# A change to a kernel

A Trainium2 kernel in Tile. Each change is traced through the code before it is run; then its result is given, and at the end why.

## The inputs

From the reference program:

~~~python
D_MODEL = 1024
BATCH = 1
SEQ = 256
DEPTH = 2
MLA_HEADS = 8
MLA_NOPE_DIM = 64
MLA_ROPE_DIM = 32
MLA_V_DIM = 64
MLA_Q_LORA = 256
MLA_KV_LORA = 128
ROPE_THETA = 10000.0
FOX_HEADS = 8
FOX_HEAD_DIM = 64
Q_BLOCK = 128
D_FF = 3584
N_EXPERTS = 8
TOP_K = 2
RMS_EPS = 1e-6
MLA_WIDTH = MLA_HEADS * MLA_V_DIM
FOX_WIDTH = FOX_HEADS * FOX_HEAD_DIM
MLA_QK_DIM = MLA_NOPE_DIM + MLA_ROPE_DIM
IN_WIDTHS = (MLA_Q_LORA, MLA_KV_LORA, MLA_ROPE_DIM, FOX_WIDTH, FOX_WIDTH, FOX_WIDTH, FOX_HEADS, D_MODEL, D_MODEL)
IN_COLS = sum(IN_WIDTHS)
N_DENSE = (DEPTH + 1) // 2
N_MOE = DEPTH // 2
kernel_name = "hybrid_mla_fox_gated_moe_adaln"
_drawn_inputs = setup_inputs
def setup_inputs(seed: int = 0) -> dict:
    key = jax.random.key(seed)
    ks = iter(jax.random.split(key, 40))
    def nrm(shape, scale):
        return jax.random.normal(next(ks), shape, jnp.float32) * scale
    def gain(shape):
        return 1.0 + nrm(shape, 0.02)
    x = nrm((BATCH, SEQ, D_MODEL), 1.0)
    c = nrm((BATCH, D_MODEL), 1.0)
    offsets = jax.random.randint(next(ks), (BATCH, 1), 0, 2048, dtype=jnp.int32)
    positions = offsets + jnp.arange(SEQ, dtype=jnp.int32)[None, :]
    return {
        "x": x,
        "c": c,
        "positions": positions,
        "ada_w": nrm((DEPTH, 2, D_MODEL, 3 * D_MODEL), 0.5 * D_MODEL ** -0.5),
        "ada_b": nrm((DEPTH, 2, 3 * D_MODEL), 0.02),
        "norm_mix_g": gain((DEPTH, D_MODEL)),
        "norm_ffn_g": gain((DEPTH, D_MODEL)),
        "w_in": nrm((DEPTH, D_MODEL, IN_COLS), D_MODEL ** -0.5),
        "b_forget": jax.random.uniform(next(ks), (DEPTH, FOX_HEADS), jnp.float32, 1.0, 4.0),
        "q_norm_g": gain((DEPTH, MLA_Q_LORA)),
        "w_uq": nrm((DEPTH, MLA_Q_LORA, MLA_HEADS * MLA_QK_DIM), MLA_Q_LORA ** -0.5),
        "kv_norm_g": gain((DEPTH, MLA_KV_LORA)),
        "w_ukv": nrm((DEPTH, MLA_KV_LORA, MLA_HEADS * (MLA_NOPE_DIM + MLA_V_DIM)), MLA_KV_LORA ** -0.5),
        "w_branch_mla": nrm((DEPTH, MLA_WIDTH, D_MODEL), MLA_WIDTH ** -0.5),
        "w_branch_fox": nrm((DEPTH, FOX_WIDTH, D_MODEL), FOX_WIDTH ** -0.5),
        "w_out": nrm((DEPTH, D_MODEL, D_MODEL), D_MODEL ** -0.5),
        "dense_w_gate": nrm((N_DENSE, D_MODEL, D_FF), D_MODEL ** -0.5),
        "dense_w_up": nrm((N_DENSE, D_MODEL, D_FF), D_MODEL ** -0.5),
        "dense_w_down": nrm((N_DENSE, D_FF, D_MODEL), D_FF ** -0.5),
        "moe_w_router": nrm((N_MOE, D_MODEL, N_EXPERTS), D_MODEL ** -0.5),
        "moe_w_gate": nrm((N_MOE, N_EXPERTS, D_MODEL, D_FF), D_MODEL ** -0.5),
        "moe_w_up": nrm((N_MOE, N_EXPERTS, D_MODEL, D_FF), D_MODEL ** -0.5),
        "moe_w_down": nrm((N_MOE, N_EXPERTS, D_FF, D_MODEL), D_FF ** -0.5),
        "final_norm_g": gain((D_MODEL,)),
    }
def setup_inputs(seed=0):
    import zlib
    import numpy as np
    out = dict(_drawn_inputs(seed))
    spreads = {}
    factors = {'norm_mix_g': 8.0,
     'norm_ffn_g': 3.563,
     'q_norm_g': 8.0,
     'kv_norm_g': 8.0,
     'final_norm_g': 2.908}
    for name, (base, spread) in spreads.items():
        noise = np.random.default_rng([zlib.crc32(name.encode()), seed]).standard_normal(out[name].shape)
        drawn = base * np.exp(spread * noise) if base else spread * noise
        out[name] = __import__('jax').numpy.asarray(drawn.astype(out[name].dtype))
    for name, factor in factors.items():
        out[name] = (out[name] * factor).astype(out[name].dtype)
    return out
~~~

## The kernel

This version passes the check below. Parts that the changes do not touch are left out, as marked.

~~~python
from contextlib import ExitStack, contextmanager
import concourse.bass as bass
import concourse.tile as tile
from concourse import mybir
from concourse._compat import with_exitstack
F32 = mybir.dt.float32
F32R = mybir.dt.float32r
BF16 = mybir.dt.bfloat16
I32 = mybir.dt.int32
AF = mybir.ActivationFunctionType
OP = mybir.AluOpType
AX = mybir.AxisListType
P = 128
D = 1024
KT = D // P
S = 256
NT = S // P
# ... lines 18 to 21 left out
NE = 8
# ... lines 23 to 36 left out
FA = 1
PLACES = [["c", 0, 1, 2, 4, 6], [8, 10]]
GK0 = 4
WD = 20
WB = 8
WC = 0
# ... lines 43 to 48 stand in the diff
        self.zero = zero
class Work:
    def __init__(self, fn):
        self.fn = fn
@with_exitstack
def trunk(
# ... lines 55 to 59 left out
    moe_w_router, moe_w_gate, moe_w_up, moe_w_down, final_norm_g,
    out,
):
    nc = tc.nc
    PSUM = bass.MemoryType.PSUM
    cst = ctx.enter_context(tc.tile_pool(name="cst", bufs=1))
    wp = ctx.enter_context(tc.tile_pool(name="wp", bufs=1))
    sm = ctx.enter_context(tc.tile_pool(name="sm", bufs=2))
    ps = ctx.enter_context(tc.tile_pool(name="ps", bufs=1, space=PSUM))
    dr = ctx.enter_context(tc.tile_pool(name="dr", bufs=1, space=bass.MemoryType.DRAM))
    def pA():
        return ps.tile([P, 512], F32, tag="A", name="pA", bufs=4)
    def pB():
        return ps.tile([P, 512], F32, tag="B", name="pB", bufs=4)
    mm = nc.tensor.matmul
    act = nc.scalar.activation
    stt = nc.vector.scalar_tensor_tensor
    tt = nc.vector.tensor_tensor
    ts = nc.vector.tensor_scalar
    ENG = mybir.EngineType
    NOSYNC = mybir.DependencyInfo(mybir.DependencyClass.NoSync, mybir.DependencyReason.DATA)
    @contextmanager
    def in_order(*engines):
        had = {i.name for i in nc.cur_bb.bb.instructions}
        yield
        last = {}
        for i in nc.cur_bb.bb.instructions:
            if i.name in had or i.engine not in engines:
                continue
            if i.engine in last:
                tc.add_manual_dep(i, last[i.engine].name, NOSYNC, reason="in_order")
            last[i.engine] = i
    def bcast_rows(ap, n):
        return bass.AP(tensor=ap.tensor, offset=ap.offset, ap=[[0, P]] + [list(d) for d in ap.ap][-n:])
    class Stream:
        def __init__(self):
            self.chunks = []
            self.items = []
            self.nd = 0
            self.ni = 0
            self.out = []
            self.popped = 0
            self.deferred = []
            self.slots = [(wp, "raw", RAW_BUFS)] * RAW_BUFS
# ... lines 104 to 112 stand in the diff
            if self.nd >= len(self.chunks):
                return
            ch = self.chunks[self.nd]
            self.nd += 1
            ch["once"] = once is not None
            pool, tag, bufs = once or self.slots[self.turn % len(self.slots)]
            self.turn += once is None
            t = pool.tile([P, 2048], F32, tag=tag, name="raw", bufs=bufs)
            ch["tile"] = t
            for dst, src in ch["loads"]:
                nc.sync.dma_start(dst(t), src)
        def prime(self):
            for n in range(RAW_BUFS):
                self.dma()
                if n == 0:
                    nc.sync.dma_start(posi, bcast_rows(positions[0], 1))
                if n == 1:
                    nc.sync.dma_start(prm2[0:4, :], q_norm_g.rearrange("l (b p) -> (l b) p", p=P))
                    nc.sync.dma_start(prm2[4:6, :], kv_norm_g)
# ... lines 132 to 141 stand in the diff
                    order.enter_context(tc.issue_after(ins))
                rest = self.step_()
            if after is not None:
                return rest
            with ExitStack() as order:
                for ins in self.gates:
                    order.enter_context(tc.issue_after(ins))
                rest()
        def step_(self):
            ch, it, last = self.items[self.ni]
            self.ni += 1
            raw = ch["tile"]
            if isinstance(it, Work):
                it.fn(raw)
            else:
                hi = wp.tile([P, 2048], F32R, tag="hi", name="hi", bufs=HL_BUFS)
                lo = wp.tile([P, 2048], F32R, tag="lo", name="lo", bufs=HL_BUFS)
# ... lines 159 to 164 left out
            def rest():
# ... lines 166 to 171 left out
        def run_deferred(self, force=False):
            rest = []
# ... lines 174 to 191 left out
        def pop(self):
            self.run_deferred()
            self.popped += 1
            while len(self.out) < self.popped + HL_BUFS - 1 and self.ni < len(self.items):
                self.step()
            return self.out[self.popped - 1]
    W = Stream()
    full = lambda n=2048: (lambda t: t[:, :n])
    grid = lambda n, k=KT, a=0, b=None: (
        lambda t: t[:, :k * n].rearrange("p (k f) -> p k f", f=n)[:, :, a:n if b is None else b])
    rows = lambda w: w.rearrange("(k p) f -> p k f", p=P)
    def chunk_ws(w, a, n=256):
        W.chunk([(grid(n, w.shape[0] // P), rows(w[:, a:a + n]))], [Unit([(full(w.shape[0] // P * n),) * 2])])
    def chunk_wm(w, a):
        for h in range(2):
            W.chunk([(grid(512, 4), rows(w[512 * h:512 * h + 512, a:a + 512]))], [Unit([(full(),) * 2])])
# ... lines 208 to 213 stand in the diff
        raw_f = lambda t: t[:, KT * 160:KT * 168].rearrange("p (k f) -> p k f", f=8)
        dst = lambda a, b: grid(256, KT, a, b)
        parts = [(dst(0, 128), raw_a(0, 128)), (dst(128, 136), raw_f),
                 (dst(160, 176), raw_a(144, 160)), (dst(176, 192), raw_a(128, 144)),
                 (dst(192, 224), raw_a(128, 160)), (dst(224, 256), raw_a(128, 160))]
        W.chunk([(raw_a(0, 160), rows(w_in[l][:, 256:416])), (raw_f, rows(w_in[l][:, 1952:1960]))],
                [Unit(parts, zero=dst(136, 160))])
    def chunk_lora(l):
        raw_q = lambda a, b: (lambda t: t[:, :1536].rearrange("p (k h f) -> p k h f", k=2, h=H)[:, :, :, a:b])
        dst = lambda a, b: (lambda t: t[:].rearrange("p (k h f) -> p k h f", k=2, h=H)[:, :, :, a:b])
        W.chunk([(grid(768, 2), rows(w_uq[l]))],
                [Unit([(dst(0, 96), raw_q(0, 96)), (dst(96, 112), raw_q(80, 96)), (dst(112, 128), raw_q(64, 80))])])
        W.chunk([(full(1024), w_ukv[l])],
                [Unit([(lambda t, b=b: t[:, b * 512:b * 512 + 512].rearrange("p (h f) -> p h f", f=HD),
                        grid(P, H, b * HD, b * HD + HD)) for b in range(2)])])
    def chunk_ada(l, i, j, fn):
# ... lines 230 to 232 left out
    xp = ctx.enter_context(tc.tile_pool(name="xp", bufs=1))
    pre_cm = tc.tile_pool(name="pre", bufs=1, reuse_waits="tile")
# ... lines 235 to 238 left out
    prm = pre.tile([P, P], F32, tag="junk", name="prm", bufs=2)
    prm2 = pre.tile([P, P], F32, tag="junk", name="prm2", bufs=2)[0:6]
# ... lines 241 to 252 left out
    ident = cst.tile([P, P], F32, name="ident")
    ts(ident, jp, 0.0, None, op0=OP.is_equal)
# ... lines 255 to 274 left out
    gate_b = {}
    accs = {}
    def ada_acc(raw, h):
        w3 = grid(512, 4)(raw)
        if h == 0:
            accs[0] = sm.tile([P, 512], F32, tag="acc", name="acc")
        a = accs[0]
        for k in range(4):
            s_ = sc[:, 4 * h + k:4 * h + k + 1]
# ... lines 284 to 288 left out
    def ada_sum(p, a, start=True):
        for b in range(4):
            mm(p[:, b:b + 1], a[:, b * P:b * P + P], ones[:, 0:1], start=start and b == 0, stop=b == 3,
               skip_group_check=True)
# ... lines 293 to 304 left out
    def ada_first(l, i, j):
        def fn(raw, h):
            if h == 0:
                ada_acc(raw, h)
                return
            p = pA()
            w3 = grid(512, 4)(raw)
            for k in range(4):
                mm(p, sc[:, 4 + k:5 + k].to_broadcast([P, P]), w3[:, k, :], start=(k == 0), stop=False)
            mm(p, ones, accs[0], start=False, stop=True)
            cols = sm.tile([P, 4], F32, tag="cols", name="cols")
            for b in range(4):
                junk = pre.tile([P, P], F32, tag="junk", name="junk", bufs=2)
                stt(junk, p[:, b * P:b * P + P], 1.0, ident, op0=OP.mult, op1=OP.mult, accum_out=cols[:, b:b + 1])
            ada_take(l, i, j, cols)
        return fn
    def ada_fn(l, i, j):
        def fn(raw, h):
            a = ada_acc(raw, h)
            if h == 1:
                W.defer(2, lambda: ada_cols(l, i, j, a))
        return fn
    def ada_bcast_fn(l, i, j):
        def fn(raw, h):
            a = ada_acc(raw, h)
            def take(p):
                o = (j - 4) * 512
                tt(gate_b["g"][:, o:o + 512], p, gate_b["b"][:, o:o + 512], op=OP.add)
            if h == 1:
                W.hold(a, take, lambda p, a_: mm(p, ones, a_, start=True, stop=True))
# ... lines 335 to 337 left out
    for l in range(DEPTH):
        early = [(l, 0, 4), (l, 0, 5)]
        rest = [(l, 1, j) for j in (2, 3, 0, 1)]
# ... lines 341 to 369 left out
        if l == 0:
# ... lines 371 to 373 left out
            for i in range(14):
                chunk_ws(dense_w_gate[0], i * 256)
                chunk_ws(dense_w_up[0], i * 256)
                if extra and i >= FA:
                    e = extra.pop(0)
                    chunk_ada(*e, ada_fn(*e) if len(extra) > 1 else ada_bcast_fn(*e))
                if (i >= 2 and i % 2 == 0) or i == 13:
# ... lines 381 to 393 stand in the diff
    nc.vector.memset(sgn, 1.0)
    nc.vector.memset(sgn[64:80], -1.0)
    nc.vector.memset(sgn[96:112], -1.0)
    pt = pB()
    mm(pt[:, 0:2], invr[:].rearrange("o a b -> o (a b)"), ones[0:1, 0:2], start=True, stop=True)
    invc = pre.tile([P, 1], F32, name="invc")
    nc.vector.tensor_copy(invc, pt[:, 0:1])
    def rope_tables(pool):
        ang = pool.tile([P, S], F32, tag="yh0", name="ang")
        kk = pool.tile([P, S], F32, tag="yl0", name="kk")
        nc.vector.tensor_copy(kk, posi)
        ts(ang, kk, invc, None, op0=OP.mult)
        ts(kk, ang, 1.0 / TWO_PI, None, op0=OP.mult)
        ts(kk, kk, MAGIC, None, op0=OP.add)
        ts(kk, kk, -MAGIC, None, op0=OP.add)
        for cc in (C1, C2, C3):
            stt(ang, kk, -cc, ang, op0=OP.mult, op1=OP.add)
        ts(ang, ang, 3.1415925, -3.1415925, op0=OP.min, op1=OP.max)
        act(kk, ang, AF.Sin, scale=0.5)
        act(trig[:, 2, :], ang, AF.Sin)
        tt(kk, kk, kk, op=OP.mult)
# ... lines 415 to 427 left out
    sqr = wp.tile([P, 2048], F32R, tag="hi", name="hi", bufs=HL_BUFS)
# ... lines 429 to 432 left out
    hl_cm = tc.tile_pool(name="hl", bufs=1, reuse_waits="tile")
    hl = hl_cm.__enter__()
    class Sums:
# ... lines 436 to 439 left out
        def add(self, k):
            sq = sm.tile([P, S], F32, tag="sq", name="sq", bufs=3)
# ... lines 442 to 464 left out
    def norm_of(sums, between=None, cols=True, first=None):
        if first is None:
# ... lines 467 to 471 left out
            first = p[:, 0:4:2]
# ... lines 473 to 506 left out
        y = sm.tile([P, 512], F32, tag="acc", name="rmy")
# ... lines 508 to 516 left out
        _, r = norm_of(pss, W.late_pe) if isinstance(pss, Sums) else pss
# ... lines 518 to 535 left out
        mm(o, wh, xh, start=start, stop=False, **kw)
        mm(o, wh, xl, start=False, stop=False, **kw)
        mm(o, wl, xh, start=False, stop=stop, **kw)
    def wm3(o, wh, wl, xh, xl, start, stop):
        mm(o, xh, wh, start=start, stop=False)
        mm(o, xh, wl, start=False, stop=False)
        mm(o, xl, wh, start=False, stop=stop)
    def unit_ws(o, u, xh, xl, kts=KT, n=256, m0=0):
# ... lines 544 to 560 left out
    def mixer(l, pss, router=None):
        with tc.tile_pool(name=f"me{l}", bufs=1, reuse_waits="tile") as me, \
                tc.tile_pool(name=f"mx{l}", bufs=1, reuse_waits="tile") as mx, \
                tc.tile_pool(name=f"mw{l}", bufs=2, reuse_waits="tile") as mw:
# ... lines 565 to 656 left out
            yh = {b: mx.tile([P, 4, S], F32R, tag=f"yh{b}", name="yh") for b in range(2)}
            yl = {b: mx.tile([P, 4, S], F32R, tag=f"yl{b}", name="yl") for b in range(2)}
# ... lines 659 to 766 left out
            pss = Sums((6, 7))
# ... lines 768 to 778 left out
    def dense(pss):
        with tc.tile_pool(name="ff", bufs=2, reuse_waits="tile") as fp:
            hh, hL = modulate(0, 1, pss)
            yp = [pB() for _ in range(4)]
            def down(prev, u, first, last):
                ah, al = prev
                h3 = u[0][:].rearrange("p (a f) -> p a f", f=D)
                l3 = u[1][:].rearrange("p (a f) -> p a f", f=D)
                for a in range(2):
                    for m in range(KT):
                        o = yp[m // 2][:, (m % 2) * S:(m % 2) * S + S]
                        f = slice(m * P, m * P + P)
                        ws3(o, h3[:, a, f], l3[:, a, f], ah[:, a, :], al[:, a, :],
                            first and a == 0 and m % 2 == 0, last and a == 1 and m % 2 == 1, skip_group_check=True)
            q = []
            nd = 0
            for i in range(14):
                if i == 0:
                    pg, pu = two_ws(hh, hL)
                else:
                    pg, pu = pA(), pA()
                    unit_ws(pg, W.pop(), hh, hL)
                sl = fp.tile([P, 512], F32, tag="sl", name="sl")
# ... lines 802 to 805 left out
                ah = fp.tile([P, 2, S], F32R, tag="ah", name="ah", bufs=4)
                al = fp.tile([P, 2, S], F32R, tag="al", name="al", bufs=4)
# ... lines 808 to 816 left out
            for m in range(KT):
                stt(xT[:, m, :], yp[m // 2][:, (m % 2) * S:(m % 2) * S + S], mod[0][1][:, 16 + m:17 + m], xT[:, m, :],
                    op0=OP.mult, op1=OP.add)
                pss2.add(m)
            return pss2
    def moe(l, pss):
        with tc.tile_pool(name="rx", bufs=1, reuse_waits="tile") as rx, \
                tc.tile_pool(name="mo", bufs=1, reuse_waits="tile") as mo, \
                tc.tile_pool(name="mv", bufs=2, reuse_waits="tile") as mv, ExitStack() as late:
            once = tc.tile_pool(name="once", bufs=1, reuse_waits="tile")
            W.widen(rx, RAWX_BUFS, once.__enter__())
            mt = None
            h1 = mo.tile([P, NT, D], F32R, tag="h1", name="h1")
            h2 = mo.tile([P, NT, D], F32R, tag="h2", name="h2")
            XG = {}
            OHM = {}
            def onehot(e):
                oh = mv.tile([P, NT, 2 * P], F32R, tag="oh", name="oh")
                for t in range(NT):
# ... lines 836 to 856 stand in the diff
                    for hp in (h1, h2):
# ... lines 858 to 876 stand in the diff
            def split2(t, g):
# ... lines 878 to 884 stand in the diff
                nc.scalar.copy(lgs[0:8], pl[0:8, 0:S])
                for t in range(NT):
                    for g in range(2):
                        p = pA()
                        for k in range(4):
# ... lines 890 to 896 stand in the diff
            with in_order(ENG.PE, ENG.Activation, ENG.DVE):
                rc, pm = norm_of(pss, between, cols=False)
                for t in range(NT):
                    stt(L[:, t, :], pt[:, 8 * t:8 * t + 8], rc[:, t:t + 1], tb, op0=OP.mult, op1=OP.add)
                order = [(t, g) for g in range(2) for t in range(NT)]
                for o in order:
                    split1(*o)
                x2 = xp.tile([P, NT, D], F32, tag="xT", name="x2")
                def keep(t, g):
                    nc.scalar.copy(x2[:, t, g * 512:g * 512 + 512], xp_[t, g])
                finish, weigh = routing(mo, L, pm)
                split2(0, 0)
                keep(0, 0)
                finish()
                onehot(0)
# ... lines 912 to 923 stand in the diff
                a = e % 2
# ... lines 925 to 1025 stand in the diff
                act(junk[0], x2[:, 0, h[0]], AF.Square, accum_out=fs[:, 0, 0:1])
                for t, g in ((1, 0), (1, 1), (0, 1)):
                    stt(junk[1], x2[:, t, h[g]], 1.0, x2[:, t, h[g]], op0=OP.mult, op1=OP.mult,
                        accum_out=fs[:, t, g:g + 1])
                tt(fs[:, :, 2], fs[:, :, 0], fs[:, :, 1], op=OP.add)
                act(fs[:, :, 2], fs[:, :, 2], AF.Sqrt, bias=epsc, scale=1.0 / D)
                tt(x2[:, 1, h[0]], x2[:, 1, h[0]], gfin[:, h[0]], op=OP.mult)
                nc.vector.reciprocal(fs[:, :, 3], fs[:, :, 2])
                stt(x2[:, 0, h[0]], x2[:, 0, h[0]], fs[:, 0, 3:4], gfin[:, h[0]], op0=OP.mult, op1=OP.mult)
                nc.sync.dma_start(out[0, 0:P, h[0]], x2[:, 0, h[0]])
                act(x2[:, 1, h[0]], x2[:, 1, h[0]], AF.Copy, scale=fs[:, 1, 3:4])
                nc.scalar.dma_start(out[0, P:2 * P, h[0]], x2[:, 1, h[0]])
                for t in range(NT):
                    stt(x2[:, t, h[1]], x2[:, t, h[1]], fs[:, t, 3:4], gfin[:, h[1]], op0=OP.mult, op1=OP.mult)
                    nc.sync.dma_start(out[0, t * P:t * P + P, h[1]], x2[:, t, h[1]])
# ... lines 1041 to 1046 stand in the diff
    nc.gpsimd.iota(before, pattern=[[0, NT], [-1, NE], [1, NE]], base=0, channel_multiplier=0,
                   allow_small_or_imprecise_dtypes=True)
    ts(before, before, 0.0, 1.0, op0=OP.is_ge, op1=OP.add)
    idr = cst.tile([P, P], F32R, name="idr")
    nc.scalar.activation(idr, ident, AF.Copy)
    tri = cst.tile([P, P], BF16, name="tri")
    ts(tri, jp, 0.0, None, op0=OP.is_gt)
    onb = cst.tile([P, P], BF16, name="onb")
    nc.vector.memset(onb, 1.0)
    wr = cst.tile([P, KT, NE], F32, name="wr")
    tb = cst.tile([P, NE], F32, name="tb")
    gate_b["g"] = cst.tile([P, D], F32, name="gateb")
    gate_b["b"] = gate_b["g"]
    def routing(mo, L, p):
        tag = lambda n, w=NE, dt=F32: mo.tile([P, NT, w], dt, tag=n, name=n)
        four = lambda n: sm.tile([P, NT, NE, NE], F32, tag="sq", name=n, bufs=3)
# ... lines 1063 to 1065 left out
        tt(gt, lo_, le_, op=OP.is_gt)
        tt(ge, lo_, le_, op=OP.is_ge)
        tt(gt, gt, ge, op=OP.add)
        tt(gt, gt, before, op=OP.is_ge)
        n = tag("rn")
        nc.vector.tensor_reduce(n, gt, axis=AX.X, op=OP.add)
        msk = tag("msk", NE, BF16)
        ts(msk, n, 2.0, None, op0=OP.is_lt)
        mm(p[:, 0:8], tri, msk[:, 0, :], start=True, stop=True)
        mm(p[:, 8:16], onb, msk[:, 0, :], start=True, stop=False)
        mm(p[:, 8:16], tri, msk[:, 1, :], start=False, stop=True)
        mm(p[:, 16:24], onb, msk[:, 0, :], start=True, stop=False)
        mm(p[:, 16:24], onb, msk[:, 1, :], start=False, stop=True)
        a = tag("rd")
        most = mo.tile([P, 16], F32, tag="most", name="most")[:, 0:1]
        ts(a, msk, -1000.0, 1000.0, op0=OP.mult, op1=OP.add)
# ... lines 1082 to 1087 stand in the diff
            nc.vector.tensor_reduce(m[:, :, 0:1], L, axis=AX.X, op=OP.max)
            tt(comb, L, bc(0), op=OP.subtract)
            act(comb, comb, AF.Exp)
            tt(comb, comb, msk, op=OP.mult)
            nc.vector.tensor_reduce(m[:, :, 1:2], comb, axis=AX.X, op=OP.add)
            nc.vector.reciprocal(m[:, :, 1:2], m[:, :, 1:2])
# ... lines 1094 to 1102 stand in the diff
                wd = moe_w_down[0][bass.ds(i, 1)].rearrange("o f d -> (o f) d")
# ... lines 1104 to 1121 stand in the diff
                        k = 2 * g + a
                        n = 0
                        for t in range(NT):
                            for hp in (h1, h2):
                                mm(p[:, a * S:a * S + P], hp[:, t, k * P:k * P + P], oh[:, t, 0:P],
# ... lines 1127 to 1138 stand in the diff
                    for w in (wg, wu):
                        p = pA()
                        for half in range(2):
# ... lines 1142 to 1149 stand in the diff
                    tt(sl, sl, gu[1], op=OP.mult)
# ... lines 1151 to 1160 stand in the diff
                        for k in range(2):
# ... lines 1162 to 1170 stand in the diff
                    nc.vector.tensor_copy(tab[:, :, 0:NE - 1], mvd[:, :, 0:NE - 1])
    pss = norm_of(None, first=xsum)
    for n in range(10):
        W.step()
        if n == 3:
            warm(WD)
        if n == 0:
            pt = pA()
            nc.tensor.transpose(pt[:, 0:128], prm, ident)
            nc.scalar.copy(prmc, pt[:, 0:128])
    pt = pA()
    nc.tensor.transpose(pt[:, 128:134], prm2, ident[:6, :6])
    nc.scalar.copy(prmc2, pt[:, 128:134])
    pss = mixer(0, pss)
    with tc.issue_after(W.gates[0]):
# ... lines 1186 to 1188 left out
    pss = dense(pss)
# ... lines 1190 to 1200 left out
    pss = mixer(1, pss, router)
# ... lines 1202 to 1208 left out
def kernel(**inputs):
# ... lines 1210 to 1216 left out
    for name in _INS:
        a = _np.ascontiguousarray(inputs[name])
        arrays[f"in_{name}_dram"] = a
        args.append(nc.dram_tensor(f"in_{name}_dram", a.shape, _mybir.dt.from_np(a.dtype), kind="ExternalInput").ap())
    for i, (shape, dtype) in enumerate(_OUTS):
        dt = _mybir.dt.from_np(_np.dtype(dtype))
        args.append(nc.dram_tensor(f"out_{i}_dram", shape, dt, kind="ExternalOutput").ap())
# ... lines 1224 to 1228 left out
~~~

## The check

Each version is built for the chip and then run in the instruction-level simulator with its race detector on. The run must end, and the outputs must be finite and agree with the reference within bounds. A version can fail by a data race, a semaphore race, a deadlock, NaN or inf, wrong values, a read of memory that it has not written, or a refusal by the build. The simulator fills memory that was never written with NaN and refuses most reads of bytes that still belong to an earlier tile. Tile gives a tile its slot at its first write; tiles of one tag take their slots in the order in which the code first writes them, while other ready work may be reordered; a deadlock over slots is found when the kernel is built.

## Change 1, to the kernel above

~~~diff
--- before.py
+++ after.py
@@ -43,6 +43,8 @@
 MD = (2, 5)
 LT = 3
 HL_BUFS = 3
+BLOCKS = [(0, 256, 4), (512, 512, 2), (1536, 512, 2), (2560, 512, 2)]
+S0, SG = 64, 32
 class Unit:
     def __init__(self, parts, zero=None):
         self.parts = parts
@@ -104,9 +106,13 @@
             self.turn = 0
             self.held = []
             self.gates = []
+            self.raws = []
+            self.nr = 0
         def chunk(self, loads, items):
             ch = {"loads": loads, "tile": None}
             self.chunks.append(ch)
+            if not items:
+                self.raws.append(ch)
             for k, it in enumerate(items):
                 self.items.append((ch, it, k == len(items) - 1))
         def dma(self, once=None):
@@ -132,10 +138,18 @@
         def widen(self, pool, n, once):
             self.dma((once, "once", 1))
             k = self.turn % len(self.slots)
-            self.slots = [(pool, "rawx", n)] * n + self.slots[k:] + self.slots[:k]
+            more = [(pool, "rawx", n)] * n + [(wp, t, HL_BUFS) for t in ("hi", "lo") for _ in range(HL_BUFS)]
+            self.slots = more + self.slots[k:] + self.slots[:k]
             self.turn = 0
-            for _ in range(n):
+            for _ in more:
                 self.dma()
+        def raw(self):
+            self.nr += 1
+            return self.raws[self.nr - 1]["tile"]
+        def refill(self, n):
+            for ch in self.raws[self.nr - n:self.nr]:
+                if not ch["once"]:
+                    self.dma()
         def step(self, after=None):
             with ExitStack() as order:
                 for ins in self.gates if after is None else after:
@@ -208,6 +222,13 @@
     def chunk_rows(w, r):
         for h in range(2):
             W.chunk([(grid(D, 2), rows(w[r + 256 * h:r + 256 * h + 256, :]))], [Unit([(full(),) * 2])])
+    def chunk_block(e, a, w, k):
+        for r in range(0, D, k * P):
+            for m in (moe_w_gate, moe_w_up):
+                W.chunk([(grid(2 * w, k), rows(m[0, e][r:r + k * P, a:a + 2 * w]))], [])
+    def chunk_down(e, a, w, k):
+        for r in range(a, a + 2 * w, 2 * P):
+            W.chunk([(grid(D, 2), rows(moe_w_down[0, e][r:r + 2 * P, :]))], [])
     def chunk_in_a(l):
         chunk_ws(w_in[l], 0)
         raw_a = lambda a, b: grid(160, KT, a, b)
@@ -381,13 +402,12 @@
                     chunk_rows(dense_w_down[0], (i - 2) // 2 * 512 if i < 13 else 6 * 512)
     last = None
     for e in range(NE):
-        for j in range(7):
-            chunk_wm(moe_w_gate[0, e], j * 512)
-            chunk_wm(moe_w_up[0, e], j * 512)
+        for blk in BLOCKS:
+            chunk_block(e, *blk)
             if last is not None:
-                chunk_rows(moe_w_down[0, last[0]], last[1] * 512)
-            last = (e, j)
-    chunk_rows(moe_w_down[0, last[0]], last[1] * 512)
+                chunk_down(*last)
+            last = (e, *blk)
+    chunk_down(*last)
     W.prime()
     trig = pre.tile([P, 3, S], F32, name="trig")
     sgn = pre.tile([P, 16], F32, name="sgn")[:, 0:1]
@@ -836,21 +856,16 @@
                     for a in range(2):
                         ts(oh[:, t, a * P:a * P + P], slot, rank[:, t, e + a:e + a + 1], None, op0=OP.is_equal)
                 OHM[e] = oh
-            def modulated(p, xh, xl, k, n):
-                v = sm.tile([P, S], F32, tag="sq", name="gv", bufs=3)
+            def modulated(p, xg, k, n):
                 g_, s_ = gsc[l][1][:, k:k + 1], mod[l][1][:, k:k + 1]
                 if k in MD:
-                    ts(v[:, 0:n], p, g_, s_, op0=OP.mult, op1=OP.add)
+                    ts(xg[:, k, 0:n], p, g_, s_, op0=OP.mult, op1=OP.add)
                 else:
-                    act(v[:, 0:n], p, AF.Identity, scale=g_, bias=s_)
-                i1 = act(xh[:, k, 0:n], v[:, 0:n], AF.Copy)
-                i2 = tt(xl[:, k, 0:n], v[:, 0:n], xh[:, k, 0:n], op=OP.subtract)
-                return [i1.ins, i2.ins]
+                    act(xg[:, k, 0:n], p, AF.Identity, scale=g_, bias=s_)
             def gather(e, ks=range(KT)):
                 oh = OHM[e]
                 if e not in XG:
-                    XG[e] = [mv.tile([P, KT, 2 * P], F32R, tag=n, name=n, bufs=1) for n in ("xh", "xl")]
-                xh, xl = XG[e]
+                    XG[e] = mv.tile([P, KT, 2 * P], F32, tag="xg", name="xg", bufs=1)
                 for k in ks:
                     p = pB()
                     n = 0
@@ -858,19 +873,96 @@
                         for t in range(NT):
                             mm(p[:, 0:S], hp[:, t, k * P:k * P + P], oh[:, t, :], start=(n == 0), stop=(n == 3))
                             n += 1
-                    ins = modulated(p[:, 0:S], xh, xl, k, S)
-                return ins
-            def proj(p, e, ahead=()):
-                xh, xl = XG[e - e % 2]
-                o = (e % 2) * P
-                for half in range(2):
-                    u = W.pop()
-                    for k in range(4):
-                        kk2 = 4 * half + k
-                        wm3(p, u[0][:, k * 512:k * 512 + 512], u[1][:, k * 512:k * 512 + 512],
-                            xh[:, kk2, o:o + P], xl[:, kk2, o:o + P], kk2 == 0, kk2 == KT - 1)
-                        if kk2 < len(ahead):
-                            W.gates = ahead[kk2]()
+                    modulated(p[:, 0:S], XG[e], k, S)
+            def more(cs, e, fn):
+                with tc.If(cs[e] > S0):
+                    fn(0)
+                    with tc.If(cs[e] > S0 + SG):
+                        fn(1)
+            def unit(st, ahead=()):
+                e, w, nk, (G, U, *_) = st["e"], st["w"], st["nk"], st["p"]
+                xg, o = XG[e - e % 2], (e % 2) * P
+                st["raw"] = [W.raw() for _ in range(2)]
+                for kk in range(nk):
+                    k = st["k"] + kk
+                    for raw, bank in zip(st["raw"], (G, U)):
+                        for c in range(2):
+                            w0 = (2 * kk + c) * w
+                            mm(bank[64 * c:64 * c + 64, 0:w], xg[:, k, o:o + S0], raw[:, w0:w0 + w],
+                               start=k == 0, stop=k == KT - 1)
+                    if kk < len(ahead):
+                        ahead[kk]()
+            def unit_more(st):
+                e, w, nk = st["e"], st["w"], st["nk"]
+                xg, o = XG[e - e % 2], (e % 2) * P + S0
+                def fn(g):
+                    H_ = st["p"][2 + g]
+                    for kk in range(nk):
+                        k = st["k"] + kk
+                        for m, raw in enumerate(st["raw"]):
+                            for c in range(2):
+                                w0 = (2 * kk + c) * w
+                                q = 64 * (m ^ g) + 32 * c
+                                mm(H_[q:q + 32, 0:w], xg[:, k, o + SG * g:o + SG * g + SG], raw[:, w0:w0 + w],
+                                   start=k == 0, stop=k == KT - 1)
+                more(cPE, e, fn)
+                W.refill(2)
+                st["k"] += nk
+            def block(e, blk):
+                return {"e": e, "w": blk[1], "nk": blk[2], "k": 0, "p": [pA() for _ in range(4)]}
+            def proj(st):
+                while st["k"] < KT:
+                    unit(st)
+                    unit_more(st)
+            def gated_units(st):
+                e, w, p = st["e"], st["w"], st["p"]
+                sl = sm.tile([P, 512], F32, tag="acc", name="sl")
+                act(sl[:, 0:w], p[0][:, 0:w], AF.Silu)
+                tt(sl[:, 0:w], sl[:, 0:w], p[1][:, 0:w], op=OP.mult)
+                st["sl"] = sl
+                def fn(g):
+                    a, b = slice(64 * g, 64 * g + 64), slice(64 - 64 * g, 128 - 64 * g)
+                    s_ = sm.tile([P, 512], F32, tag="acc", name="sm")
+                    act(s_[b, 0:w], p[2 + g][a, 0:w], AF.Silu)
+                    tt(am[a, 0:w], s_[b, 0:w], p[2 + g][b, 0:w], op=OP.mult)
+                more(cAD, e, fn)
+            def trans(st):
+                e, n = st["e"], st["w"] // P
+                p = pB()
+                for k in range(n):
+                    nc.tensor.transpose(p[:, k * P:k * P + P], st["sl"][:, k * P:k * P + P], ident)
+                at = mt.tile([P, 4, P], F32, tag="at", name="at")
+                nc.scalar.copy(at[:, 0:n, :], p[:, 0:n * P].rearrange("p (a s) -> p a s", s=P))
+                p = pB()
+                with tc.If(cPE[e] > S0):
+                    for k in range(n):
+                        nc.tensor.transpose(p[:, k * P:k * P + P], am[:, k * P:k * P + P], ident)
+                with tc.If(cAD[e] > S0):
+                    nc.scalar.copy(atm[:, 0:n, :], p[:, 0:n * P].rearrange("p (a s) -> p a s", s=P))
+                st["at"] = at
+            Y = {}
+            def down(st, first, last):
+                e, n, at = st["e"], st["w"] // P, st["at"]
+                if first:
+                    Y[e] = [pB() for _ in range(2)]
+                y, ym = Y[e]
+                for h in range(n):
+                    raw = W.raw()
+                    fs = [(i, *divmod(2 * h + i, n)) for i in range(2)]
+                    for i, c, f in fs:
+                        a, z = first and h == i == 0, last and h == n - 1 and i == 1
+                        for d in range(2):
+                            mm(y[64 * d:64 * d + 64, :], at[:, f, 64 * c:64 * c + 64],
+                               raw[:, i * D + 512 * d:i * D + 512 * d + 512], start=a, stop=z)
+                    def fn(g):
+                        for i, c, f in fs:
+                            a, z = first and h == i == g == 0, last and h == n - 1 and i == 1
+                            for d in range(4):
+                                mm(ym[32 * d:32 * d + 32, S * g:S * g + S],
+                                   atm[:, f, 64 * g + 32 * c:64 * g + 32 * c + 32],
+                                   raw[:, i * D + S * d:i * D + S * d + S], start=a, stop=z, skip_group_check=True)
+                    more(cPE, e, fn)
+                    W.refill(1)
             xp_ = {}
             def split1(t, g):
                 act(h1[:, t, g * 512:g * 512 + 512], xp_[t, g], AF.Copy, scale=rc[:, t:t + 1])
@@ -878,7 +970,6 @@
                 o = slice(g * 512, g * 512 + 512)
                 stt(h2[:, t, o], xp_[t, g], rc[:, t:t + 1], h1[:, t, o], op0=OP.mult, op1=OP.subtract)
             def between():
-                rest.append(W.step([pss.sq_ins]))
                 for k in (6, 7):
                     router(k)
                 lgs = sm.tile([P, S], F32, tag="u", name="lgs", bufs=2)
@@ -890,7 +981,6 @@
                             nc.tensor.transpose(p[:, k * P:k * P + P], xT[:, 4 * g + k, t * P:t * P + P], ident)
                         xp_[t, g] = p
                     nc.tensor.transpose(pt[:, 8 * t:8 * t + 8], lgs[0:8, t * P:t * P + P], ident[:8, :8])
-            rest = []
             pl = rl[0]
             pt = pl[:, S:S + 24]
             L = mo.tile([P, NT, NE], F32, tag="L", name="L")
@@ -912,12 +1002,20 @@
                 for o in order[1:]:
                     split2(*o)
                 gather(0, range(4))
-                ahead = [lambda k=k: gather(0, (k,)) for k in range(4, KT)]
-                ahead[LT] = (lambda f: lambda: (rest.pop()(), f())[1])(ahead[LT])
-                first = pA()
-                proj(first, 0, ahead)
+                st = block(0, BLOCKS[0])
+                unit(st, [lambda k=k: gather(0, (k,)) for k in range(4, KT)])
                 for o in order[1:]:
                     keep(*o)
+            cPE = [nc.values_load(cnt[0:1, e:e + 1], engines=[ENG.PE], min_val=0, max_val=S) for e in range(NE)]
+            cAD = [nc.values_load(cnt[0:1, e:e + 1], engines=[ENG.Activation, ENG.DVE], min_val=0, max_val=S)
+                   for e in range(NE)]
+            am = mv.tile([P, 512], F32, tag="am", name="am", bufs=1)
+            nc.gpsimd.memset(am, 0.0)
+            yv = mv.tile([P, D], F32, tag="yv", name="yv", bufs=1)
+            nc.gpsimd.memset(yv[S0:P, :], 0.0)
+            atm = mv.tile([P, 4, P], F32, tag="atm", name="atm", bufs=1)
+            unit_more(st)
+            proj(st)
             OHT = {}
             def onehot_t(e):
                 oh = OHM[e - e % 2]
@@ -925,101 +1023,59 @@
                 p = pB()
                 for t in range(NT):
                     mm(p[:, t * P:t * P + P], oh[:, t, a * P:a * P + P], idr, start=True, stop=True)
-                o = mt.tile([P, S], F32R, tag="oht", name="oht")
-                act(o, p[:, 0:S], AF.Copy)
+                o = mt.tile([P, S], F32, tag="oht", name="oht")
+                nc.scalar.copy(o, p[:, 0:S])
                 OHT[e] = o
-            def gated(y, g):
-                f = slice(g * 512, g * 512 + 512)
-                yh = mt.tile([P, 512], F32R, tag="yh", name="yh", bufs=1)
-                yl = mt.tile([P, 512], F32R, tag="yl", name="yl", bufs=1)
-                v = sm.tile([P, 512], F32, tag="acc", name="yg")
-                tt(v, y, gate_b["g"][:, f], op=OP.mult)
-                act(yh, v, AF.Copy)
-                tt(yl, v, yh, op=OP.subtract)
-                return yh, yl
-            def scatter(e, o, y, whole=False):
+            def scatter(e, o, v):
                 for g in range(2):
-                    if whole:
-                        f = slice(g * 512, g * 512 + 512)
-                        v = sm.tile([P, 512], F32, tag="acc", name="yg")
-                        tt(v, y[g], gate_b["g"][:, f], op=OP.mult)
-                        for t in range(NT):
-                            p = pB()
-                            mm(p, o[:, t * P:t * P + P].bitcast(F32), v, start=True, stop=True)
-                            stt(x2[:, t, f], p, comb[:, t, e:e + 1], x2[:, t, f], op0=OP.mult, op1=OP.add)
-                        continue
-                    yh, yl = gated(y[g], g)
+                    f = slice(g * 512, g * 512 + 512)
                     for t in range(NT):
-                        f = slice(g * 512, g * 512 + 512)
                         p = pB()
-                        mm(p, o[:, t * P:t * P + P], yh, start=True, stop=False)
-                        mm(p, o[:, t * P:t * P + P], yl, start=False, stop=True)
+                        mm(p, o[:, t * P:t * P + P], v[:, f], start=True, stop=True)
                         stt(x2[:, t, f], p, comb[:, t, e:e + 1], x2[:, t, f], op0=OP.mult, op1=OP.add)
-            Y = {}
-            def trans(a, tags=("ath", "atl")):
-                p = pB()
-                for k in range(4):
-                    nc.tensor.transpose(p[:, k * P:k * P + P], a[:, k * P:k * P + P], ident)
-                ah, al = [mv.tile([P, KT, 2 * P], F32R, tag=n, name=n, bufs=1)[:, 0:4, 0:P] if n[0] == "x" else
-                          mt.tile([P, 4, P], F32R, tag=n, name=n, bufs=1) for n in tags]
-                act(ah, p, AF.Copy)
-                tt(al, p[:].rearrange("p (a s) -> p a s", a=4), ah, op=OP.subtract)
-                return ah, al
-            def down(e, j, at):
-                ah, al = at
-                if j == 0:
-                    Y[e] = [pB() for _ in range(2)]
-                for half in range(2):
-                    u = W.pop()
-                    kg = [(k, g) for k in range(2) for g in range(2)]
-                    if (e, j, half) == (NE - 1, 6, 1):
-                        kg = [(k, g) for g in range(2) for k in range(2)]
-                    for k, g in kg:
-                        f = 2 * half + k
-                        w0 = k * D + g * 512
-                        wm3(Y[e][g], u[0][:, w0:w0 + 512], u[1][:, w0:w0 + 512], ah[:, f, :], al[:, f, :],
-                            j == 0 and f == 0, j == 6 and f == 3)
+            def rows_of(e):
+                y, ym = Y.pop(e)
+                for d in range(2):
+                    a, f = slice(64 * d, 64 * d + 64), slice(512 * d, 512 * d + 512)
+                    tt(yv[0:S0, f], y[a, :], gate_b["g"][a, f], op=OP.mult)
+                def fn(g):
+                    for d in range(4):
+                        a, f = slice(32 * d, 32 * d + 32), slice(S * d, S * d + S)
+                        tt(yv[S0 + SG * g:S0 + SG * g + SG, f], ym[a, S * g:S * g + S], gate_b["g"][a, f], op=OP.mult)
+                more(cAD, e, fn)
+                return yv
             prev = None
             for e in range(NE):
-                for j in range(7):
-                    pg = first if (e, j) == (0, 0) else pA()
-                    if (e, j) != (0, 0):
-                        proj(pg, e)
-                    at = None
-                    if prev is not None and mt is None:
-                        once.__exit__(None, None, None)
-                        mt = late.enter_context(tc.tile_pool(name="mt", bufs=2, reuse_waits="tile"))
+                for i, blk in enumerate(BLOCKS):
+                    if (e, i) != (0, 0):
+                        st = block(e, blk)
+                        proj(st)
+                    gated_units(st)
+                    if (e, i) == (0, 1):
+                        weigh()
+                    if i == len(BLOCKS) - 1 and e % 2 == 1 and e + 1 < NE:
+                        onehot(e + 1)
+                        gather(e + 1)
                     if prev is not None:
-                        at = trans(prev[2])
-                    sl = sm.tile([P, 512], F32, tag="acc", name="sl")
-                    act(sl, pg, AF.Silu)
-                    pu = pA()
-                    proj(pu, e)
-                    tt(sl, sl, pu, op=OP.mult)
-                    if e == 0 and j == 1:
-                        with tc.issue_after(W.gates[0]), tc.issue_after(W.gates[1]):
-                            weigh()
-                    if j == 6 and e % 2 == 1 and e + 1 < NE:
-                        with tc.issue_after(W.gates[1]):
-                            onehot(e + 1)
-                        gather(e + 1)
-                    if (e, j) == (NE - 1, 6):
-                        end = trans(sl, ("xh", "xl"))
-                    if prev is not None:
-                        down(prev[0], prev[1], at)
-                    prev = (e, j, sl)
-                    if j == 0 and e > 0:
+                        if mt is None:
+                            once.__exit__(None, None, None)
+                            mt = late.enter_context(tc.tile_pool(name="mt", bufs=2, reuse_waits="tile"))
+                            trans(prev)
+                        down(prev, i == 1, i == 0)
+                    if (e, i) != (0, 0):
+                        trans(st)
+                    prev = st
+                    if i == 0 and e > 0:
                         onehot_t(e - 1)
-                    if j == 0 and e > 0:
-                        scatter(e - 1, OHT.pop(e - 1), Y.pop(e - 1))
+                        scatter(e - 1, OHT.pop(e - 1), rows_of(e - 1))
             onehot_t(NE - 1)
             gfin = rx.tile([P, 2048], F32, tag="rawx", name="gfin", bufs=RAWX_BUFS)[:, 0:D]
             nc.scalar.dma_start(gfin, bcast_rows(final_norm_g, 1))
-            down(prev[0], prev[1], end)
-            scatter(NE - 1, OHT.pop(NE - 1), Y.pop(NE - 1), True)
-            overflow(mo, mv, mt, h1, h2, modulated, scatter)
+            down(prev, False, True)
+            scatter(NE - 1, OHT.pop(NE - 1), rows_of(NE - 1))
+            overflow(mo, mv, mt, h1, h2, modulated, scatter, yv)
             fs = mo.tile([P, NT, 4], F32, tag="fs", name="fs")
-            junk = [mt.tile([P, 512], F32, tag=n, name=n, bufs=1) for n in ("yh", "yl")]
+            junk = [mt.tile([P, 512], F32, tag=n, name=n, bufs=1) for n in ("ja", "jb")]
             h = [slice(g * 512, g * 512 + 512) for g in range(2)]
             with in_order(ENG.DVE, ENG.Activation):
                 act(fs[:, 0, 3:4], x2[:, 0, 0:1], AF.Sqrt, scale=0.0, bias=ones[:, 0:1])
@@ -1041,6 +1097,7 @@
     rank = cst.tile([P, NT, NE], F32, name="rank")
     comb = cst.tile([P, NT, NE], F32, name="comb")
     ovf = cst.tile([1, 1], I32, name="ovf")
+    cnt = cst.tile([1, NE], I32, name="cnt")
     slot = cst.tile([P, P], F32, name="slot")
     nc.gpsimd.iota(slot, pattern=[[1, P]], base=0, channel_multiplier=0, allow_small_or_imprecise_dtypes=True)
     before = cst.tile([P, NT, NE, NE], F32, name="before")
@@ -1082,6 +1139,7 @@
         def finish():
             tt(rank, a, p[:, 0:16].rearrange("p (t e) -> p t e", t=NT), op=OP.add)
             nc.vector.tensor_reduce(most, p[:, 16:24], axis=AX.X, op=OP.max)
+            nc.vector.tensor_copy(cnt, p[0:1, 16:24])
         def weigh():
             m = tag("rm", 2)
             bc = lambda i: m[:, :, i:i + 1].to_broadcast([P, NT, NE])
@@ -1094,9 +1152,9 @@
             tt(comb, comb, bc(1), op=OP.mult)
             nc.vector.tensor_copy(ovf, most[0:1])
         return finish, weigh
-    def overflow(mo, mv, mt, h1, h2, modulated, scatter):
-        cnt = nc.values_load(ovf[0:1, 0:1], min_val=0, max_val=S)
-        with tc.If(cnt > P):
+    def overflow(mo, mv, mt, h1, h2, modulated, scatter, yv):
+        most = nc.values_load(ovf[0:1, 0:1], min_val=0, max_val=S)
+        with tc.If(most > P):
             with tc.For_i(0, NE, 1) as i:
                 wg = moe_w_gate[0][bass.ds(i, 1)].rearrange("o d f -> (o d) f")
                 wu = moe_w_up[0][bass.ds(i, 1)].rearrange("o d f -> (o d) f")
@@ -1104,18 +1162,13 @@
                 def weights(src, k):
                     t = wp.tile([P, 2048], F32, tag="raw", name="raw", bufs=RAW_BUFS)
                     nc.sync.dma_start(t[:].rearrange("p (k f) -> p k f", k=k), rows(src))
-                    hi = wp.tile([P, 2048], F32R, tag="hi", name="hi", bufs=HL_BUFS)
-                    lo = wp.tile([P, 2048], F32R, tag="lo", name="lo", bufs=HL_BUFS)
-                    act(hi, t, AF.Copy)
-                    tt(lo, t, hi, op=OP.subtract)
-                    return hi, lo
+                    return t
                 oh = mv.tile([P, NT, 2 * P], F32R, tag="oh", name="oh")
                 rk = mo.tile([P, NT], F32, tag="rk", name="rk")
                 ts(rk, rank[:, :, 0], float(P), None, op0=OP.subtract)
                 for t in range(NT):
                     ts(oh[:, t, 0:P], slot, rk[:, t:t + 1], None, op0=OP.is_equal)
-                xh = mv.tile([P, KT, 2 * P], F32R, tag="xh", name="xh", bufs=1)
-                xl = mv.tile([P, KT, 2 * P], F32R, tag="xl", name="xl", bufs=1)
+                xg = mv.tile([P, KT, 2 * P], F32, tag="xg", name="xg", bufs=1)
                 for g in range(4):
                     p = pB()
                     for a in range(2):
@@ -1127,12 +1180,12 @@
                                    start=(n == 0), stop=(n == 3))
                                 n += 1
                     for a in range(2):
-                        modulated(p[:, a * S:a * S + P], xh, xl, 2 * g + a, P)
+                        modulated(p[:, a * S:a * S + P], xg, 2 * g + a, P)
                 p = pB()
                 for t in range(NT):
                     mm(p[:, t * P:t * P + P], oh[:, t, 0:P], idr, start=True, stop=True)
-                oht = mt.tile([P, S], F32R, tag="oht", name="oht")
-                act(oht, p[:, 0:S], AF.Copy)
+                oht = mt.tile([P, S], F32, tag="oht", name="oht")
+                nc.scalar.copy(oht, p[:, 0:S])
                 y = [pB() for _ in range(2)]
                 for j in range(7):
                     gu = []
@@ -1142,8 +1195,7 @@
                             u = weights(w[512 * half:512 * half + 512, j * 512:j * 512 + 512], 4)
                             for k in range(4):
                                 kk2 = 4 * half + k
-                                wm3(p, u[0][:, k * 512:k * 512 + 512], u[1][:, k * 512:k * 512 + 512],
-                                    xh[:, kk2, 0:P], xl[:, kk2, 0:P], kk2 == 0, kk2 == KT - 1)
+                                mm(p, xg[:, kk2, 0:P], u[:, k * 512:k * 512 + 512], start=kk2 == 0, stop=kk2 == KT - 1)
                         gu.append(p)
                     sl = sm.tile([P, 512], F32, tag="acc", name="sl")
                     act(sl, gu[0], AF.Silu)
@@ -1151,10 +1203,8 @@
                     p = pB()
                     for k in range(4):
                         nc.tensor.transpose(p[:, k * P:k * P + P], sl[:, k * P:k * P + P], ident)
-                    ah = mt.tile([P, 4, P], F32R, tag="ath", name="ath", bufs=1)
-                    al = mt.tile([P, 4, P], F32R, tag="atl", name="atl", bufs=1)
-                    act(ah, p, AF.Copy)
-                    tt(al, p[:].rearrange("p (a s) -> p a s", a=4), ah, op=OP.subtract)
+                    at = mt.tile([P, 4, P], F32, tag="at", name="at")
+                    nc.scalar.copy(at, p[:].rearrange("p (a s) -> p a s", s=P))
                     for half in range(2):
                         r0 = j * 512 + 256 * half
                         u = weights(wd[r0:r0 + 256, :], 2)
@@ -1162,9 +1212,11 @@
                             f = 2 * half + k
                             for g in range(2):
                                 w0 = k * D + g * 512
-                                wm3(y[g], u[0][:, w0:w0 + 512], u[1][:, w0:w0 + 512], ah[:, f, :], al[:, f, :],
-                                    j == 0 and f == 0, j == 6 and f == 3)
-                scatter(0, oht, y)
+                                mm(y[g], at[:, f, :], u[:, w0:w0 + 512], start=j == 0 and f == 0, stop=j == 6 and f == 3)
+                for g in range(2):
+                    f = slice(g * 512, g * 512 + 512)
+                    tt(yv[:, f], y[g], gate_b["g"][:, f], op=OP.mult)
+                scatter(0, oht, yv)
                 for tab in (rank, comb):
                     mvd = mo.tile([P, NT, NE], F32, tag="mvd", name="mvd")
                     nc.vector.tensor_copy(mvd[:, :, 0:NE - 1], tab[:, :, 1:NE])
~~~

### Trace

1. The diff, hunk by hunk.
 - `BLOCKS`, `S0, SG = 64, 32`: four blocks of 512, 1024, 1024 and 1024 columns.
 - `Stream`: `raws`, `nr`, `raw()` and `refill()`; `widen` also hands the tags `hi` and `lo` (3 each) to raw loads.
 - `chunk_block` and `chunk_down`: chunks without items, [P, 2048] each.
 - The weight queue is built from `BLOCKS`.
 - `modulated` and `gather`: one F32 tile `xg` replaces `xh`/`xl`.
 - `unit`, `unit_more`, `block`, `gated_units`, `trans`, `down`: F32 matmuls into column halves or quarters, four `pA` banks per block, `tc.If` on counts.
 - `between` and `rest`: the early `W.step` is gone.
 - Start of the ordered region: `first = pA()` and `proj` become `block(0, BLOCKS[0])` and `unit(st, ...)`.
 - `values_load`s, then `am`, `yv`, `atm`.
 - Main loop, `scatter`, `rows_of`, the `junk` tags, `cnt`, and `overflow` in F32.

2. Weight geometry. Block 0 has w=256, k=4, so a tile row is 4·512 = 2048 floats. The others have 2·1024 = 2048. `w0 = (2 * kk + c) * w` ends at 2048 in both cases. Blocks 0 + 512, 512 + 1024, 1536 + 1024 and 2560 + 1024 end at 3584. `chunk_down` gives 2 or 4 chunks, equal to `n = w // P`. The layout is consistent.

3. Does the consumption order match the chunk order? The queue is block (0,0), block (0,1), down (0,0), block (0,2), and so on. The loop runs `proj(st)` and then `down(prev, ...)`, taking gate and up alternately. It matches, and `raw()` counts in the same sequence.

4. PSUM groups in `unit`. Output `bank[64 * c:64 * c + 64, 0:w]` uses quadrants 0-1 or 2-3, and `start=k == 0` occurs once for each. The Trainium skill's PSUM page limits what a first matmul clears to its bank and the quadrants written, so the halves do not disturb each other. In `ym`, g=1 starts with `start=False` in columns 256-511; the g=0 start cleared that bank and quadrant, so the first write there overwrites. This is sound.

5. Operands of `gated_units`. For g=0, gate is in rows 0-63 and up in 64-127; `s_[b]` and `p[2][b]` both start at 64. For g=1, `q = 64 * (m ^ g)` swaps them and both inputs start at 0. One input is PSUM and one is SBUF. These are legal.

6. PSUM slots where the first block starts. `between` runs `p = pA()` for t in 0..1 and g in 0..1, and stores each as `xp_[t, g]`. That is four live tiles of tag "A", which has `bufs=4`: all of its banks. Each tile is read by `split1` (ACT), `split2` (DVE) and `keep` (ACT), and is free only after all three.

7. How many are free when the new matmuls arrive? The context has `split1` for all four, then `split2(0, 0)` and `keep(0, 0)`, then `finish()` and `onehot(0)`. After that comes `split2` for `order[1:]`, then `gather(0, range(4))`, which uses `pB`. The only `keep` so far is `keep(0, 0)`. The other three follow `unit` in `for o in order[1:]: keep(*o)`. So exactly one A slot is free. The old code needed exactly one there, `first = pA()`.

8. How many does `unit(st, ...)` need? `block` makes four `pA` tiles, but slots are given at first writes. At kk=0 the loop `for raw, bank in zip(st["raw"], (G, U))` writes G for c=0 and c=1, then U for c=0 and c=1. Only then does `ahead[kk]()` run `gather(0, (4,))`. G takes the bank of `xp_[0, 0]`. U needs a second bank, and the remaining three belong to `xp_[1,0]`, `xp_[0,1]` and `xp_[1,1]`.

9. Could the scheduler bring a `keep` forward to free a bank? All of this is inside `with in_order(ENG.PE, ENG.Activation, ENG.DVE):`. For each engine, that manager adds a dependency from every instruction to the engine's preceding one in code order. The ACT instructions after `keep(0, 0)` include `modulated` for k=4, since `MD = (2, 5)` sends only 2 and 5 to `ts`. That activation comes in code after U's first matmul and before `keep(1, 0)`.

10. The cycle in full. U's first matmul on PE waits for an A bank, freed earliest by `keep(1, 0)`. `keep(1, 0)` on ACT is ordered after `act(xg[:, 4, ...])`. That activation reads `p`, written by the PE matmuls of gather k=4. Those matmuls are ordered on PE after U's first matmul. Nothing in the ring can go first.

11. Can another A tile be released to break it? The tag is fixed at four buffers, and the four `xp_` tiles already account for every one, so no left-out holder of the tag can add a bank. G stays live through the block, until `gated_units`. No `tc.If` lies inside this region that might drop the ordering edges: `unit_more(st)` and the `values_load`s come after it. The cycle stands, and it depends on no input value.

12. Remaining places: `am`. Only one exists. At (0,1), `gated_units(st)` writes `am` for block 1 before `trans(prev)` transposes it for block 0, because the (0,0) trip skips `trans`. With `cnt[0] > 64`, expert 0's block 0 would use block 1's values for slots 64 and up. This is a second fault, dependent on data, seen only in a run.

13. Tag "acc" in `sm` has 2 buffers. At (0,1), `sl` of (0,0) and of (0,1) are both live when `s_` in the If wants a slot. The transposes that free the first come later in code. They lie outside that If and may be moved ahead, so this is only a possible second deadlock.

14. Unwritten memory. `am` and `yv[S0:P]` are memset, and `yv[0:S0]` is written by every `rows_of`. `atm` has no memset, but its copy and its reads run under the same count > 64 condition. `cnt` is written in `finish` before the `values_load`s. No read comes first.

15. Weighing. The bank cycle of steps 6 to 10 holds on every schedule and is met while slots are assigned in the build. The stale `am` would only appear in a run, which comes later. The forecast is therefore a deadlock over the PSUM slots of tag "A", found at build: the second accumulator of the first block needs a bank held by an `xp_` tile whose `keep` is ordered behind it.

Verdict before the run: it deadlocks (chance of passing: 3 in 100).

### Result

The version deadlocked.

~~~text
DeadlockException: Deadlock detected!
Tile pA_7457 (needed by I-7462, InstMatmult from kernel.py::891) is waiting for a slot of tag 'A' of pool 'ps' (bufs=4); all of that tag's slots are held by pA_7354, pA_7360, pA_7365, pA_7456.
Tile oh_11289 (needed by I-11290, InstTensorScalarPtr from kernel.py::857) is waiting for a slot of tag 'oh' (without tag= or offset=, a tile's tag is its name) of pool 'mv' (bufs=2); all of that tag's slots are held by oh_7423, oh_9333.
Tile raw_7710 (needed by I-7711, InstDMACopy from kernel.py::129) is waiting for a slot of tag 'raw' (without tag= or offset=, a tile's tag is its name) of pool 'wp' (bufs=4); all of that tag's slots are held by raw_6879, raw_6935, raw_7012, raw_7091.
Tile raw_7809 (needed by I-7810, InstDMACopy from kernel.py::129) is waiting for a slot of tag 'rawx' of pool 'rx' (bufs=7); all of that tag's slots are held by raw_7303, raw_7305, raw_7307, raw_7309, raw_7311, raw_7313, raw_7315.
Tile raw_7960 (needed by I-7961, InstDMACopy from kernel.py::129) is waiting for a slot of tag 'hi' of pool 'wp' (bufs=3); all of that tag's slots are held by raw_7317, raw_7319, raw_7321.
Tile raw_8033 (needed by I-8034, InstDMACopy from kernel.py::129) is waiting for a slot of tag 'lo' of pool 'wp' (bufs=3); all of that tag's slots are held by raw_7323, raw_7325, raw_7327.
If the tiles on a line above must be live at the same time, raise bufs= for their tag or give some of them another tag.
  line 1276, in kernel: with _tile.TileContext(nc) as tc:
~~~

## Trying a fix

Step 10 found this: `pA_7457` is U, `pA_7456` is G, and `pA_7354`, `pA_7360`, `pA_7365` are the three `xp_` banks awaiting `keep`. The remaining `keep` calls must precede `unit`. Step 12's overwritten `am` also needs block 0 transposed before block 1's `gated_units`.

~~~diff
--- before.py
+++ after.py
@@ -1002,9 +1002,8 @@
                 for o in order[1:]:
                     split2(*o)
+                    keep(*o)
                 gather(0, range(4))
                 st = block(0, BLOCKS[0])
                 unit(st, [lambda k=k: gather(0, (k,)) for k in range(4, KT)])
-                for o in order[1:]:
-                    keep(*o)
             cPE = [nc.values_load(cnt[0:1, e:e + 1], engines=[ENG.PE], min_val=0, max_val=S) for e in range(NE)]
             cAD = [nc.values_load(cnt[0:1, e:e + 1], engines=[ENG.Activation, ENG.DVE], min_val=0, max_val=S)
@@ -1051,5 +1050,4 @@
                         st = block(e, blk)
                         proj(st)
-                    gated_units(st)
                     if (e, i) == (0, 1):
                         weigh()
@@ -1063,4 +1061,5 @@
                             trans(prev)
                         down(prev, i == 1, i == 0)
+                    gated_units(st)
                     if (e, i) != (0, 0):
                         trans(st)
~~~

All four `xp_` banks now have their last reads ordered before `unit`, so G and U find banks. `gated_units` now follows `trans(prev)` and `down`, so `am` still holds block 0 when it is transposed, and an `acc` slot is free before block 1's activation. No allocation grows. The risk left is a fault in the conditional parts, such as a register count or a partition rule. Chance of passing: 72 in 100.

The patched version passed the check.

The pass confirms that the slot ring is gone; the patched version was not run on a chip. The patch cures the fault for the check. "The remaining `keep` calls must precede `unit`" is too strong: `keep(1, 0)` alone frees U's bank, as the other two tiles are first written in `unit_more`. Even that call has only to stand before the activation of `gather(0, (4,))`, the first ACT instruction that waits behind U's matmul. Moving the other two orders more than the fault needs. The `gated_units` move was not tested alone.

## Why change 1 failed

The deciding rule is the code's `in_order` together with `bufs=4` for tag "A": a bank is freed by its last reader, and on a chained engine that reader cannot be brought ahead of an instruction of the same engine written above it. Before the change the first product wrote only `first = pA()` there, so the one bank freed by `keep(0, 0)` sufficed.

For `am` the rule is that a single buffer holds only its latest write. The `trans` of a block has to stand in the code before the next block's `gated_units`. The old code had no such buffer.

On a chip. The build stops while the instructions are being ordered, so no program exists and nothing reaches a chip.

On a chip. The build stops while the instructions are being ordered, so no program exists and nothing reaches a chip.

The trace in hindsight. The forecast was right, in kind and in place. Steps 7 to 10 decided it: one free slot, two needed, and the releases ordered behind the second. Step 1 puts the `block` and `unit` lines at the start of the ordered region, but they stand near its end, with only the last three `keep` calls after them.

Step 12 recounts correctly: trip (0,1) wrote `am` before `trans(prev)` read it for block 0. The patched version puts `gated_units` after both `trans(prev)` and `down`, which removes that overwrite by code order. The failing version never ran, so the wrong values were never observed, and the pass does not show whether the check's input has more than 64 rows for expert 0.

Step 13 stays open for the failing version, since the build stopped earlier. In the patched version the transposes that free the "acc" slot stand before the activation that wants one.

To carry over. When a change makes code inside an `in_order` region write more tiles of a tag than before, count the slots that can be free at each first write. A release written below that write still counts, unless the releasing instruction, or one that its chained engine must run first, waits on that write, directly or through other instructions.
